# Two-layer transformer trunk: gated feed-forwards, attention mixers, RMS norms, 512 tokens

A Trainium2 kernel in Tile, and a series of changes to it. Each change is traced through the code, then its result is given.

`WeightStream` loads weight pieces by DMA into two `raw` slots and splits each on ACT and DVE into `hi` and `lo` parts, so that `product` forms each product from three matmuls in PSUM. In the mixers, projection groups run on PE while `Interleave` resumes generator tasks (head norms, rotary products, scores, transposes, value products) between their matmuls and after them. A task is resumed when its counted tokens are free and the modelled `Clock` says that its operands are ready, or when a forced step picks it among those whose tokens are free. The code's order under `tc.manual_schedule()` therefore follows from that modelled clock, while Tile provides slots and semaphores. `Last` gathers the final squares, spreads the reciprocal root over partitions with a matmul by `ones`, scales `X` and stores it.

## The inputs

The reference program's inputs, by name, type and shape:

~~~text
x_prompt: float32 [1, 256, 1024]
x_sample: float32 [1, 256, 1024]
ffn1_norm: float32 [2, 1024]
ffn1_w_gate: float32 [2, 1024, 2816]
ffn1_w_up: float32 [2, 1024, 2816]
ffn1_w_down: float32 [2, 2816, 1024]
mix_norm: float32 [2, 1024]
ab_w_in: float32 [1, 1024, 3072]
ab_w_out: float32 [1, 1024, 1024]
a_q_norm: float32 [1, 64]
a_k_norm: float32 [1, 64]
a_lambda_q1: float32 [1, 64]
a_lambda_k1: float32 [1, 64]
a_lambda_q2: float32 [1, 64]
a_lambda_k2: float32 [1, 64]
a_sub_norm: float32 [1, 128]
b_q_norm: float32 [1, 64]
b_k_norm: float32 [1, 64]
b_rpb: float32 [1, 8, 15, 31]
c_w_in: float32 [1, 1024, 1536]
c_w_out: float32 [1, 1024, 1024]
c_q_norm: float32 [1, 64]
c_k_norm: float32 [1, 64]
ffn2_norm: float32 [2, 1024]
ffn2_w_gate: float32 [2, 1024, 2816]
ffn2_w_up: float32 [2, 1024, 2816]
ffn2_w_down: float32 [2, 2816, 1024]
final_norm: float32 [2, 1024]
~~~

## The kernel

This version passes the check below. Parts that the changes do not touch are left out, as marked.

~~~python
import math
from contextlib import ExitStack
import concourse.bass as bass
import concourse.tile as tile
from concourse import mybir
from concourse._compat import with_exitstack
F32 = mybir.dt.float32
F32R = mybir.dt.float32r
AF = mybir.ActivationFunctionType
ALU = mybir.AluOpType
AX = mybir.AxisListType
PSUM = bass.MemoryType.PSUM
P = 128
D = 1024
KC = D // P
T = 512
DFF = 2816
NFC = DFF // P
NH = 2
HF = NFC // NH
EPS = 1e-6
LAMBDA_INIT = 0.8 - 0.6 * math.exp(-0.3 * 0)
STAGES = 6
CST = {}
# ... lines 25 to 29 left out
NCST = _n
NPER = CST["lam"][0]
SIGNAL = 0.13
BANKS = {"acc": 3, "sc": 2, "tr": 2, "pv": 1}
class Clock:
    def __init__(self):
        self.t = {"pe": 0.0, "act": 0.0, "dve": 0.0, "pool": 0.0}
        self.at = {}
        self.used = {}
        self.rings = {}
    def spans(self, ap):
        pitch = max(ap.ap[0][0], 1)
        lo = ap.offset % pitch
        hi = lo + sum(st * (n - 1) for st, n in ap.ap[1:])
        name = ap.tensor.name
        return [(name, b) for b in range(lo // 128, hi // 128 + 1)]
    def ready(self, *waits):
        t = 0.0
        for w in waits:
            if isinstance(w, tuple):
                key, n = w
                last = self.rings.get(key, [])[-BANKS[key]:]
                last = last[:max(0, n - (BANKS[key] - len(last)))]
                t = max([t] + [self.used.get(name, 0.0) for name in last])
            else:
                t = max([t] + [self.at.get(k, (0.0, None))[0] for k in self.spans(w)])
        return t
    def alloc(self, t, key, bufs):
        ring = self.rings.setdefault(key, [])
        name = t.tensor.name
# ... lines 60 to 62 left out
        return t
    def issue(self, eng, cost, outs, ins):
        start = self.t[eng]
        for ap in outs + ins:
# ... lines 67 to 77 left out
class Engine:
    def __init__(self, clock, name, eng):
        self.clock = clock
        self.name = name
        self.eng = eng
    def cost(self, op, out, ins, kw):
        psum = any(a.space == PSUM for a in ins)
        n = 1
        for d in out.shape[1:]:
            n *= d
        if self.name == "pe":
            if op == "transpose":
                return 0.109
            k = 4 if kw["rhs"].dtype == F32 else 1
            return k * max(n, 64) / (2390 if out.shape[0] > 64 else 4500)
        if self.name == "act":
            return (0.05 if psum else 0.093) + n / 1200 + 0.09 * sum(hasattr(v, "tensor") for k, v in kw.items() if k != "in_")
        if self.name == "pool":
            return 0.3 + 0.17 * n
        if op == "tensor_scalar":
            return 0.07 + 0.06 * (len(ins) > 1) + n / (960 if psum else 1920)
        return 0.07 + 0.06 * (op == "scalar_tensor_tensor") + n / 960
    def __getattr__(self, op):
        f = getattr(self.eng, op)
        def call(*args, **kw):
            outs = [args[0]] + ([kw["accum_out"]] if "accum_out" in kw else [])
            ins = [a for a in args[1:] if hasattr(a, "tensor")]
            ins += [a for k, a in kw.items() if hasattr(a, "tensor") and k != "accum_out"]
            size = ins[0] if op == "tensor_reduce" else args[0]
            self.clock.issue(self.name, self.cost(op, size, ins, kw), outs, ins)
            return f(*args, **kw)
        return call
class WeightStream:
    def __init__(self, nc, A, V, clock, raw_pool, pool, pieces):
        self.nc = nc
        self.A = A
        self.V = V
        self.clock = clock
        self.raw_pool = raw_pool
        self.pool = pool
        self.pieces = pieces
        self.raw = {}
        self.ready = {}
        self.n_dma = 0
        self.n_split = 0
        self.n_use = 0
        self.col = 0
    def load_to(self, i):
        while self.n_dma <= min(i, len(self.pieces) - 1):
            src = self.pieces[self.n_dma]
            n = src.shape[1]
            t = self.raw_pool.tile([P, 2048], F32, tag="raw", name=f"raw{self.n_dma}")
# ... lines 130 to 132 left out
    def load_parts(self, n):
        src = self.pieces[0].rearrange("p (g k f) -> p g k f", g=2, k=n)
        t = self.raw_pool.tile([P, 2048], F32, tag="raw", name="raw0")
# ... lines 136 to 140 left out
    def split_part(self, n, i):
        t, _ = self.raw[0]
        if i == 0:
            hi = self.clock.alloc(self.pool.tile([P, 2048], F32R, tag="wh", name="wh0"), "wh", 3)
            lo = self.clock.alloc(self.pool.tile([P, 2048], F32R, tag="wl", name="wl0"), "wl", 3)
# ... lines 146 to 150 left out
    def split_some(self, i, cols):
# ... lines 152 to 156 left out
        if self.col == 0:
            hi = self.clock.alloc(self.pool.tile([P, 2048], F32R, tag="wh", name=f"wh{k}"), "wh", 3)
            lo = self.clock.alloc(self.pool.tile([P, 2048], F32R, tag="wl", name=f"wl{k}"), "wl", 3)
            self.ready[k] = (hi, lo)
        hi, lo = self.ready[k]
        c = slice(self.col, min(self.col + cols, n))
        self.A.activation(hi[:, c], t[:, c], AF.Copy)
        self.V.tensor_tensor(lo[:, c], t[:, c], hi[:, c].bitcast(F32), ALU.subtract)
        self.col += cols
        if self.col >= n:
            self.col = 0
            self.n_split += 1
            del self.raw[k]
        return True
    def pump(self, i, slices):
        parts = 0
        if self.n_split <= self.n_use:
            parts = -(-(2048 - self.col) // 512)
        if parts >= slices - 2 or max(self.clock.t["act"], self.clock.t["dve"]) <= self.clock.t["pe"]:
            self.split_some(i, 512)
    def split_to(self, i):
        while self.split_some(i, 2048):
            pass
# ... lines 180 to 186 left out
def hybrid_trunk_kernel(ctx, tc, x, cst, wgu1, wd1, wgu2, wd2, win_ab, wout_ab, win_c, wout_c, ali, nab, y):
    nc = tc.nc
    clock = Clock()
    V = Engine(clock, "dve", nc.vector)
    A = Engine(clock, "act", nc.scalar)
    G = Engine(clock, "pool", nc.gpsimd)
    PE = Engine(clock, "pe", nc.tensor)
    per = ctx.enter_context(tc.tile_pool(name="per", bufs=1))
    rawp = ctx.enter_context(tc.tile_pool(name="rawp", bufs=2))
    wp = ctx.enter_context(tc.tile_pool(name="wp", bufs=3))
    sm = ctx.enter_context(tc.tile_pool(name="sm", bufs=4))
    acc_p = ctx.enter_context(tc.tile_pool(name="acc_p", bufs=BANKS["acc"], space=PSUM))
    sc_p = ctx.enter_context(tc.tile_pool(name="sc_p", bufs=BANKS["sc"], space=PSUM))
    tr_p = ctx.enter_context(tc.tile_pool(name="tr_p", bufs=BANKS["tr"], space=PSUM))
    pv_p = ctx.enter_context(tc.tile_pool(name="pv_p", bufs=BANKS["pv"], space=PSUM))
    ctx.enter_context(tc.manual_schedule())
    def acc(name):
        return clock.alloc(acc_p.tile([P, T], F32, tag="acc", name=name), "acc", BANKS["acc"])
    def trp(name):
        return clock.alloc(tr_p.tile([P, T], F32, tag="tr", name=name), "tr", BANKS["tr"])
    def scp(name):
        return clock.alloc(sc_p.tile([P, T], F32, tag="sc", name=name), "sc", BANKS["sc"])
    def pvp(name):
        return clock.alloc(pv_p.tile([P, T], F32, tag="pv", name=name), "pv", BANKS["pv"])
    def small(w, name):
        return sm.tile([P, 8], F32, tag=name, name=name)[:, :w]
    pieces = []
    for l in range(2):
        for h in range(NH):
            pieces += [wgu1[l, h * HF + f] for f in range(HF)]
            pieces += [wd1[l, h, d] for d in range(KC)]
        if l == 0:
            pieces += [win_ab[i] for i in range(12)] + [wout_ab[i] for i in range(4)]
        else:
            pieces += [win_c[i] for i in range(6)] + [wout_c[i] for i in range(4)]
        for h in range(NH):
            pieces += [wgu2[l, h * HF + f] for f in range(HF)]
            pieces += [wd2[l, h, d] for d in range(KC)]
    ws = WeightStream(nc, A, V, clock, rawp, wp, pieces)
    cs = per.tile([P, NPER], F32, name="cs")
    nc.sync.dma_start(cs, cst[:, :NPER])
    X = per.tile([P, KC, T], F32, name="X")
    first = ws.load_parts(KC // 2)
    for c in range(KC):
        nc.sync.dma_start(X[:, c, :], x[c])
# ... lines 232 to 237 left out
    ident = C("ident")
    def gain(norm, l, c):
        j = (norm * 2 + l) * KC + c
        return C("gain", j, j + 1)
    ones = per.tile([P, P], F32, name="ones")
    V.memset(ones, 1.0)
    mhalf = per.tile([P, 16], F32, name="mhalf")
# ... lines 245 to 249 left out
    def pow_rsqrt(out, var):
        G.tensor_tensor(out, var, mhalf[:, :out.shape[1]], ALU.pow)
    class Norm:
        def __init__(self, gains, finals=None):
            self.gains = gains
            self.finals = finals
        def feed(self, c):
            self.feed_split(c)
            self.feed_squares(c, V)
        def feed_split(self, c):
            if c == 0:
                self.hi = per.tile([P, KC, T], F32R, tag="xh", name="xh")
                self.lo = per.tile([P, KC, T], F32R, tag="xl", name="xl")
                self.sums = [per.tile([P, T], F32, tag=f"sum{i}", name=f"sum{i}")
# ... lines 264 to 268 left out
        def feed_squares(self, c, adder, tag="sq"):
            for i, s in enumerate(self.sums):
# ... lines 271 to 273 left out
                else:
                    q = per.tile([P, T], F32, tag=tag, name="sq")
                    A.activation(q, X[:, c], AF.Square, scale=sc)
                    adder.tensor_tensor(s, s, q, ALU.add)
        def stats(self):
            ps = pvp("stat")
            n = len(self.sums)
            for i, s in enumerate(self.sums):
                for j in range(4):
                    PE.matmul(ps[:, 4 * i + j:4 * i + j + 1], lhsT=s[:, j * P:(j + 1) * P], rhs=ones[:, 0:1],
                              start=True, stop=True)
            m = small(4, "m")
            V.tensor_scalar(m, ps[:, 0:4], 1.0 / D, EPS, op0=ALU.mult, op1=ALU.add)
            self.r = per.tile([P, 4], F32, tag="r", name="r")
            pow_rsqrt(self.r, m)
            self.s = self.r
            if n == 2:
                r2 = small(4, "r2")
                V.tensor_tensor(r2, self.r, self.r, ALU.mult)
                m2 = small(4, "m2")
                V.scalar_tensor_tensor(m2, in0=ps[:, 4:8], scalar=1.0 / D, in1=r2, op0=ALU.mult, op1=ALU.mult)
                m3 = small(4, "m3")
                V.tensor_scalar(m3, m2, 1.0, EPS, op0=ALU.mult, op1=ALU.add)
                q2 = small(4, "q2")
                pow_rsqrt(q2, m3)
                self.s = per.tile([P, 4], F32, tag="s", name="s")
                V.tensor_tensor(self.s, q2, self.r, ALU.mult)
        def spread(self, r, pool, tag):
            return self.spread_done(self.spread_start(r), pool, tag)
        def spread_start(self, r):
            dg = per.tile([P, 4, P], F32, tag="sq", name="dg")
            V.tensor_tensor(dg, ident.unsqueeze(1).to_broadcast([P, 4, P]),
                            r.unsqueeze(2).to_broadcast([P, 4, P]), ALU.mult)
            return dg
        def spread_done(self, dg, pool, tag):
            ps = pvp("bc")
            PE.matmul(ps, lhsT=ones, rhs=dg.rearrange("p a b -> p (a b)"), start=True, stop=True)
            out = pool.tile([P, T], F32, tag=tag, name=tag, bufs=1)
            V.tensor_copy(out, ps)
            return out
    def product(ps, terms, first=True, last=True):
        n = len(terms)
        for i, (wh, wl, xh, xl) in enumerate(terms):
            PE.matmul(ps, lhsT=wh, rhs=xh, start=(first and i == 0), stop=False)
            PE.matmul(ps, lhsT=wh, rhs=xl, start=False, stop=False)
            PE.matmul(ps, lhsT=wl, rhs=xh, start=False, stop=(last and i == n - 1))
    def product_t(ps, terms, first=True, last=True):
        n = len(terms)
        for i, (xh, xl, wh, wl) in enumerate(terms):
# ... lines 323 to 325 left out
    def ffn(norm, nxt, boundary=None, start=False):
        with tc.tile_pool(name="ffn", bufs=2, reuse_waits="tile") as fp:
            S = None
            for h in range(NH):
                acts = []
                held = []
                for f in range(HF):
# ... lines 333 to 341 left out
                    for g, k in order:
# ... lines 343 to 353 left out
                        if spread:
                            S = norm.spread_done(dg, fp, "S")
# ... lines 356 to 358 left out
                        gs = fp.tile([P, T], F32, tag="gs", name="gs")
                        V.tensor_tensor(gs, gate, S, ALU.mult)
                        sg = fp.tile([P, T], F32, tag="sg", name="sg")
                        A.activation(sg, gs, AF.Silu)
                        us = fp.tile([P, T], F32, tag="us", name="us")
                        V.tensor_tensor(us, up, S, ALU.mult)
                        a32 = fp.tile([P, T], F32, tag="a32", name="a32")
                        V.tensor_tensor(a32, sg, us, ALU.mult)
                        ah = fp.tile([P, T], F32R, tag="ah", name="ah", bufs=HF + 3)
                        al = fp.tile([P, T], F32R, tag="al", name="al", bufs=HF + 3)
# ... lines 369 to 375 left out
                    if boundary is not None and h == 0:
                        if f == 0:
                            dg = norm.spread_start(norm.r)
                        if f == 1:
                            R = norm.spread_done(dg, fp, "R")
# ... lines 381 to 388 left out
                for d in range(KC):
                    wh, wl = ws.next()
                    wh = wh[:, :HF * P].rearrange("p (f d) -> p f d", f=HF)
                    wl = wl[:, :HF * P].rearrange("p (f d) -> p f d", f=HF)
                    ps = acc("dn")
                    product(ps, [(wh[:, f], wl[:, f], acts[f][0], acts[f][1]) for f in range(HF)])
                    V.scalar_tensor_tensor(X[:, d], in0=ps, scalar=0.5, in1=X[:, d], op0=ALU.mult, op1=ALU.add)
                    if h == NH - 1:
                        nxt.feed(d)
    class Last:
        def __init__(self, gains):
            self.gains = gains
            self.sq = {}
            self.s = per.tile([P, T], F32, tag="sum0", name="lsum")
        def feed(self, d):
            if d == 0:
                A.activation(self.s, X[:, d], AF.Square)
            else:
                q = per.tile([P, T], F32, tag="sq", name="sq")
                A.activation(q, X[:, d], AF.Square)
                V.tensor_tensor(self.s, self.s, q, ALU.add)
            A.activation(X[:, d], X[:, d], AF.Identity, scale=self.gains[d])
        def part(self, d, cols):
            if d not in self.sq:
                self.sq[d] = per.tile([P, T], F32, tag=("sq", "sum1")[d % 2], name="sq")
            A.activation(self.sq[d][:, cols], X[:, d, cols], AF.Square)
            A.activation(X[:, d, cols], X[:, d, cols], AF.Identity, scale=self.gains[d])
        def sums(self, cols, early=True, late=True):
            n = (cols.stop - cols.start) // P
            if early:
                self.ps = [scp("stat") for _ in range(n)]
            terms = [self.s, self.sq[KC - 2]] * early + [self.sq[d] for d in (KC - 1,) if late]
            for j in range(n):
                for q in terms:
                    PE.matmul(self.ps[j][:, 0:1], lhsT=q[:, cols.start + j * P:cols.start + (j + 1) * P],
                              rhs=ones[:, 0:1], start=(q is self.s), stop=(q is self.sq.get(KC - 1)))
        def mean(self, cols):
            n = (cols.stop - cols.start) // P
            m = small(n, "m")
            for j in range(n):
                V.tensor_scalar(m[:, j:j + 1], self.ps[j][:, 0:1], 1.0 / D, EPS, op0=ALU.mult, op1=ALU.add)
            self.r = small(n, "r2")
            pow_rsqrt(self.r, m)
        def spread_start(self, cols):
            n = (cols.stop - cols.start) // P
            self.dg = self.pool.tile([P, 4, P], F32, tag="gs", name="dg")[:, :n]
            V.tensor_tensor(self.dg, ident.unsqueeze(1).to_broadcast([P, n, P]),
                            self.r.unsqueeze(2).to_broadcast([P, n, P]), ALU.mult)
        def spread(self, cols):
            n = cols.stop - cols.start
            self.R = trp("bc")[:, :n]
            PE.matmul(self.R, lhsT=ones, rhs=self.dg.rearrange("p a b -> p (a b)"), start=True, stop=True)
        def put(self, cols, c0, c1):
            n = cols.stop - cols.start
            V.tensor_tensor(X[:, c0:c1, cols], X[:, c0:c1, cols],
                            self.R.unsqueeze(1).to_broadcast([P, c1 - c0, n]), ALU.mult)
            nc.sync.dma_start(y[c0:c1, :, cols].rearrange("c p t -> p c t"), X[:, c0:c1, cols])
    def down_last(acts, last):
        def weights():
            w = ws.next()
            return [a[:, :HF * P].rearrange("p (f d) -> p f d", f=HF) for a in w]
        def term(w, f, cols):
            return [(w[0][:, f], w[1][:, f], acts[f][0][:, cols], acts[f][1][:, cols])]
        def add(d, ps, cols):
            V.scalar_tensor_tensor(X[:, d, cols], in0=ps, scalar=0.5, in1=X[:, d, cols], op0=ALU.mult, op1=ALU.add)
        every = slice(0, T)
        for d in range(KC - 2):
            w = weights()
            ps = acc("dn")
            for f in range(HF):
                product(ps, term(w, f, every), f == 0, f == HF - 1)
            add(d, ps, every)
            last.feed(d)
        w = [weights(), weights()]
        a, b = slice(0, 256), slice(256, T)
        after = {
            (b, 0, 3): [(last.sums, a), (last.mean, a), (last.spread_start, a)],
            (b, 0, HF - 1): [(last.spread, a)] + [(last.put, a, c, c + 2) for c in range(0, KC, 2)],
            (b, 1, 6): [(last.sums, b, True, False)],
            (b, 1, HF - 1): [(last.sums, b, False), (last.mean, b), (last.spread_start, b), (last.spread, b)]
                            + [(last.put, b, c, c + 2) for c in range(0, KC, 2)],
        }
        for cols in (a, b):
            for j in range(2):
                ps = acc("dn")[:, :cols.stop - cols.start]
                for f in range(HF):
                    product(ps, term(w[j], f, cols), f == 0, f == HF - 1)
                    if f == HF - 1:
                        add(KC - 2 + j, ps, cols)
                        last.part(KC - 2 + j, cols)
                    for do, *args in after.get((cols, j, f), []):
                        do(*args)
    class Interleave:
        def __init__(self, **buffers):
            self.free = buffers
            self.tasks = []
        def take(self, *names):
            for n in names:
                self.free[n] -= 1
                assert self.free[n] >= 0, n
        def give(self, *names):
            for n in names:
                self.free[n] += 1
        def add(self, gen):
            t = [gen, None, None, None]
            self.tasks.append(t)
            self.run(t)
        def run(self, t):
            r = next(t[0], None)
            if r is None:
                self.tasks.remove(t)
            else:
                t[1:] = r
        def can(self, t):
            return all(self.free[n] > 0 for n in t[2])
        def step(self, force=False):
            for t in [t for t in self.tasks if not t[3]]:
                if self.can(t) and clock.ready(*t[1]) <= max(clock.t["dve"], clock.t["pe"]) + 0.3:
                    self.run(t)
            able = [t for t in self.tasks if self.can(t)]
            for t in able:
                if t[3] and clock.ready(*t[1]) <= clock.t["pe"] + 0.1:
                    self.run(t)
                    return True
            if force:
                assert able, "no task can run"
                self.run(min(able, key=lambda t: clock.ready(*t[1])))
                return True
            return False
        def need(self, name):
            while self.free[name] <= 0:
                self.step(True)
    def in_proj_group(norm, w, req, stats, il):
        wh, wl = w
        wh = wh.rearrange("p (k n) -> p k n", k=KC)
        wl = wl.rearrange("p (k n) -> p k n", k=KC)
        il.need("acc")
        ps = acc("ip")
        for j in range(2):
            t = 2 * req + j
            cols = slice(t * P, (t + 1) * P)
            for k in range(KC):
                product_t(ps[:, j * 256:(j + 1) * 256], [(norm.hi[:, k, cols], norm.lo[:, k, cols], wh[:, k], wl[:, k])],
                          k == 0, k == KC - 1)
                if k % 4 == 3:
                    ws.pump(ws.n_use + 1, 8 - (4 * req + 2 * j + k // 4))
                    if not (j == 1 and k == KC - 1):
                        il.step()
        if stats:
            norm.stats()
        return ps
    def out_proj(merged, nxt, il, korder):
        class Out:
            def __init__(self, d, w):
                self.d = d
                self.w = [a.rearrange("p (d k n) -> p d k n", d=2, k=KC) for a in w]
                self.ps = None
                self.left = list(korder)
            def bank(self):
                if not il.tasks:
                    return True
                return il.free["acc"] > 0 and clock.ready(("acc", 1)) <= clock.t["pe"]
            def some(self, n):
                done = 0
                while done < n and self.left and merged.ready(self.left[0]) and (self.ps is not None or self.bank()):
                    k = self.left.pop(0)
                    if self.ps is None:
                        il.need("acc")
                        il.take("acc")
                        self.ps = acc("op")
                    wh, wl = self.w
                    j = self.d % 2
                    product(self.ps, [(wh[:, j, k], wl[:, j, k], merged.hi[:, k], merged.lo[:, k])],
                            k == korder[0], not self.left)
                    done += 1
                if done and not self.left:
                    il.give("acc")
                    V.tensor_tensor(X[:, self.d], self.ps, X[:, self.d], ALU.add)
                    nxt.feed(self.d)
                return done
        w0 = ws.next(0)
        w1 = ws.next(0)
        outs = [Out(0, w0), Out(1, w0), Out(2, w1)]
        while il.tasks:
            ws.pump(ws.n_use, 100)
            if not il.step():
                for o in outs:
                    if o.some(2):
                        break
                else:
                    il.step(True)
        ws.split_to(ws.n_use)
        for i, o in enumerate(outs):
            o.some(KC)
            if i == 1:
                ws.split_to(ws.n_use + 1)
        Out(3, w1).some(KC)
        for dp in range(2, 4):
            w = ws.next()
            for j in range(2):
                Out(2 * dp + j, w).some(KC)
    def put_split(h, l, ps, scale=None):
        if scale is None:
            A.activation(h, ps, AF.Copy)
# ... lines 593 to 596 left out
    class Merged:
        def __init__(self, pool, il):
            self.il = il
            self.hi = pool.tile([P, KC, T], F32R, name="mh", bufs=1)
            self.lo = pool.tile([P, KC, T], F32R, name="ml", bufs=1)
            self.have = set()
        def ready(self, c):
            if not {(c, 0), (c, 1)} <= self.have:
                return False
            return not self.il.tasks or clock.ready(self.lo[:, c]) <= clock.t["pe"] + 0.1
        def put(self, c, req, ps, scale=None):
            cols = slice(req * 256, (req + 1) * 256)
            self.have.add((c, req))
            put_split(self.hi[:, c, cols], self.lo[:, c, cols], ps, scale)
    def scores(il, q, k, pool, bias, scale=None):
# ... lines 612 to 618 left out
        e = pool.tile([P, 2, 2, 256], F32, tag="e", name="e")
# ... lines 620 to 637 left out
        return e, sums
    def inverse(sums):
        rec = small(4, "rec")
        V.reciprocal(rec, sums)
        return rec
    def evacuate(out, ps):
        if clock.t["act"] <= clock.t["dve"]:
            A.activation(out, ps, AF.Copy)
        else:
            V.tensor_copy(out, ps)
    def transpose_probs(p, pool):
        tp = trp("pt")
        for kt in range(2):
            for qt in range(2):
                PE.transpose(tp[:, kt * 256 + qt * P:kt * 256 + (qt + 1) * P], p[:, qt, kt * P:(kt + 1) * P], ident)
        return tp
    def pair_unit(il, e, sums, pool, pt_bufs, values, put, needs=()):
        yield [sums], [], False
        rec = inverse(sums)
        for j in range(2):
            for qt in range(2):
                i = 2 * j + qt
                V.tensor_scalar(e[:, j, qt], e[:, j, qt], rec[:, i:i + 1], None, op0=ALU.mult)
        yield [e, ("tr", 2)], ["PT2"], True
        pts = []
        il.take("PT2")
        for j in range(2):
            tp = transpose_probs(e[:, j], pool)
            pt = pool.tile([P, 2, 256], F32, tag="PT", name="PT", bufs=pt_bufs)
            evacuate(pt.rearrange("p a b -> p (a b)"), tp)
            pts.append(pt)
        il.give("e")
        yield pts + [("pv", 1)], ["pv", *needs], True
        pv = pvp("pv")
        for kt in range(2):
            for j in range(2):
                PE.matmul(pv[64 * j:64 * j + 64, :256], lhsT=values(kt, j), rhs=pts[j][:, kt], start=(kt == 0),
                          stop=(kt == 1), skip_group_check=True)
        il.give("PT2")
        put(pv[:, :256])
    def head_norms(norm, ps, req):
        sq = per.tile([P, T], F32, tag="sq", name="hsq")
        for j in range(2):
            t = 2 * req + j
            cols = slice(j * 256, (j + 1) * 256)
            A.activation(sq[:, cols], ps[:, cols], AF.Square, scale=norm.r[:, t:t + 1])
        yield [sq], [], False
        ss = small(8, "ss")
        V.tensor_reduce(ss, sq.rearrange("p (a d) -> p a d", d=64), AX.X, ALU.add)
        ms = small(8, "ms")
        V.tensor_scalar(ms, ss, 1.0 / 64, EPS, op0=ALU.mult, op1=ALU.add)
        rs = small(8, "rs")
        pow_rsqrt(rs, ms)
        return rs
    def scaled(norm, rs, req):
        out = small(8, "rt")
        V.tensor_tensor(out.rearrange("p (t a) -> p t a", t=2), rs.rearrange("p (t a) -> p t a", t=2),
                        norm.r[:, 2 * req:2 * req + 2].unsqueeze(2).to_broadcast([P, 2, 4]), ALU.mult)
        return out
    def mixer_ab(norm, nxt):
        with tc.tile_pool(name="ab", bufs=2, reuse_waits="tile") as ap:
            il = Interleave(acc=3, T=2, qkT=2, e=2, PT=8, PT2=4, o=2, pv=1, va0=0, va1=0)
            merged = Merged(ap, il)
            V_ = {}
            tabs = {}
            lamc = per.tile([P, T], F32, tag="sq", name="lamc")[:, :256]
            nc.sync.dma_start(lamc, cst[:, NPER:NPER + 256])
            lamp = ap.tile([P, 2, 64], F32, tag="o", name="lamp", bufs=2)
            lamv = lamc.rearrange("p (a b d) -> p a b d", a=2, b=2)
            V.tensor_tensor(lamp, lamv[:, :, 0], lamv[:, :, 1], ALU.mult)
            lams = ap.tile([P, 2], F32, name="lams", bufs=1)
            V.tensor_reduce(lams, lamp, AX.X, ALU.add)
            lame = ap.tile([P, 2], F32, name="lame", bufs=1)
            A.activation(lame, lams, AF.Exp)
            coef = ap.tile([P, 4], F32, name="coef", bufs=1)
            V.memset(coef, 1.0)
            nl = ap.tile([P, 1], F32, name="nl", bufs=1)
# ... lines 715 to 717 left out
            asub = ap.tile([P, 1], F32, name="asub", bufs=1)
            V.tensor_scalar(asub, C("asub"), 1.0 - LAMBDA_INIT, None, op0=ALU.mult)
            qk = ap.tile([P, 4], F32, name="qkg", bufs=1)
# ... lines 721 to 723 left out
            def load_tab(key, src):
                t = ap.tile([P, 2, 256], F32, tag="tab", name="tab", bufs=4)
                nc.sync.dma_start(t, src)
                tabs[key] = t
            def v_group(ps, req, half, name):
                if name not in V_:
                    V_[name] = ap.tile([P, 4, 512], F32, tag="V", name=name, bufs=1)
                for j in range(2):
                    t = 2 * req + j
                    A.activation(V_[name][:, t, half * 256:(half + 1) * 256], ps[:, j * 256:(j + 1) * 256],
                                 AF.Identity, scale=norm.r[:, t:t + 1])
            def qk_prepare(ps, req, gq, unit):
                il.take("acc")
                rs = yield from head_norms(norm, ps, req)
                yield [rs], ["T"], False
                il.take("T")
                il.give("acc")
                rs = scaled(norm, rs, req)
                tt = ap.tile([P, 512], F32, tag="T", name="T")
                V.tensor_tensor(tt.rearrange("p (a d) -> p a d", d=64), ps.rearrange("p (a d) -> p a d", d=64),
                                rs.unsqueeze(2).to_broadcast([P, 8, 64]), ALU.mult)
                yield [tt, ("tr", 1)], ["qkT"], True
                il.take("qkT")
                tp = trp("qkt")
                for j in range(2):
                    for b in range(2):
                        PE.transpose(tp[:, b * 256 + j * P:b * 256 + (j + 1) * P],
                                     tt[:, j * 256 + b * P:j * 256 + (b + 1) * P], ident)
                qkh = ap.tile([P, 2, 256], F32R, tag="qkh", name="qkh", bufs=2)
                qkl = ap.tile([P, 2, 256], F32R, tag="qkl", name="qkl", bufs=2)
                for b in range(2):
                    put_split(qkh[:, b], qkl[:, b], tp[:, b * 256:(b + 1) * 256], qk[:, gq + b:gq + b + 1])
                il.give("T")
                yield [qkl, ("sc", 2)], ["e"], True
                yield from unit((qkh[:, 0], qkl[:, 0]), (qkh[:, 1], qkl[:, 1]), req)
            def na_unit(hp):
                def run(q, k, req):
                    e, sums = scores(il, q, k, ap, lambda j, qt: tabs["n", 2 * hp + j][:, qt])
                    il.give("qkT")
                    yield from pair_unit(
                        il, e, sums, ap, 8,
                        lambda kt, j: V_["vb"][:, 2 * req + kt, (2 * hp + j) * 64:(2 * hp + j + 1) * 64],
                        lambda ps: merged.put(4 + hp, req, ps))
                return run
            def diff_unit(h):
                def run(q, k, req):
                    e, sums = scores(il, q, k, ap, lambda j, qt: tabs["d", h][:, qt])
                    il.give("qkT")
                    yield [sums], [], False
                    cf = small(4, "cf")
                    V.tensor_tensor(cf, inverse(sums), coef, ALU.mult)
                    for qt in range(2):
                        V.tensor_scalar(e[:, 1, qt], e[:, 1, qt], cf[:, 2 + qt:3 + qt], None, op0=ALU.mult)
                        V.scalar_tensor_tensor(e[:, 0, qt], in0=e[:, 0, qt], scalar=cf[:, qt:qt + 1],
                                               in1=e[:, 1, qt], op0=ALU.mult, op1=ALU.add)
                    yield [e, ("tr", 1)], ["PT"], True
                    il.take("PT")
                    tp = transpose_probs(e[:, 0], ap)
                    pt = ap.tile([P, 2, 256], F32, tag="PT", name="PT", bufs=8)
                    evacuate(pt.rearrange("p a b -> p (a b)"), tp)
                    il.give("e")
                    yield [pt, ("pv", 1)], ["o", "pv", f"va{req}"], True
                    il.take("o", "pv")
                    pv = pvp("pv")
                    for qt in range(2):
                        for kt in range(2):
                            PE.matmul(pv[:, qt * P:(qt + 1) * P], lhsT=pt[:, kt, qt * P:(qt + 1) * P],
                                      rhs=V_["va"][:, 2 * req + kt, h * P:(h + 1) * P],
                                      start=(kt == 0), stop=(kt == 1))
                    il.give("PT")
                    ss = small(2, "oss")
                    o = ap.tile([P, 2, P], F32, tag="o", name="o", bufs=2)
                    for qt in range(2):
                        A.activation(o[:, qt], pv[:, qt * P:(qt + 1) * P], AF.Square, accum_out=ss[:, qt:qt + 1])
                    ms = small(2, "oms")
                    V.tensor_scalar(ms, ss, 1.0 / P, EPS, op0=ALU.mult, op1=ALU.add)
                    rs = small(2, "ors")
                    pow_rsqrt(rs, ms)
                    yield [rs], [], False
                    for qt in range(2):
                        V.tensor_scalar(o[:, qt], pv[:, qt * P:(qt + 1) * P], rs[:, qt:qt + 1], None, op0=ALU.mult)
                    il.give("pv")
                    yield [o, ("tr", 1)], [], True
                    tp = trp("ot")
                    for qt in range(2):
                        PE.transpose(tp[:, qt * P:(qt + 1) * P], o[:, qt], ident)
                    il.give("o")
                    merged.put(h, req, tp[:, :256], asub)
                return run
            for i in range(12):
# ... lines 814 to 822 left out
                for req in range(2):
# ... lines 824 to 826 left out
                    elif i < 10:
                        unit, g = (na_unit(i - 2), 2) if i < 6 else (diff_unit(i - 6), 0)
                        il.add(qk_prepare(ps, req, g, unit))
                    else:
                        v_group(ps, req, i - 10, "va")
                        if i == 11:
                            il.give(f"va{req}")
                    il.step()
            out_proj(merged, nxt, il, [4, 5, 6, 7, 0, 1, 2, 3])
    def mixer_c(norm, nxt):
        with tc.tile_pool(name="cc", bufs=2, reuse_waits="tile") as ap:
            il = Interleave(acc=3, T=2, qT=2, e=2, PT2=2, pv=1, k0=0, k1=0, v0=0, v1=0)
            merged = Merged(ap, il)
            vt = ap.tile([P, 4, 256], F32, name="cv", bufs=1)
            kTh = ap.tile([P, 4, T], F32R, name="kTh", bufs=1)
            kTl = ap.tile([P, 4, T], F32R, name="kTl", bufs=1)
            rope = {}
            o0, o1 = CST["cq"][0], NCST
            ropec = ap.tile([P, o1 - o0], F32, name="ropec", bufs=1)
# ... lines 846 to 849 left out
            for nm in ("cq", "ck"):
                rc = ap.tile([P, 2, 64], F32, name=nm + "c", bufs=1)
                rsn = ap.tile([P, 2, 64], F32, name=nm + "s", bufs=1)
                cosv = RC("cos").rearrange("p (t d) -> p t d", t=2)
                sinv = RC("sin").rearrange("p (t d) -> p t d", t=2)
                V.tensor_tensor(rc, cosv, RC(nm).unsqueeze(1).to_broadcast([P, 2, 64]), ALU.mult)
                V.tensor_tensor(rsn, sinv, RC(nm + "s").unsqueeze(1).to_broadcast([P, 2, 64]), ALU.mult)
                rope[nm] = (rc, rsn)
            def roped(ps, req, nm, buffer):
                il.take("acc")
                rs = yield from head_norms(norm, ps, req)
                while il.free[buffer] <= 0:
                    yield [], [buffer], False
                il.take(buffer)
                rc, rsn = rope[nm]
                a = ap.tile([P, 512], F32, tag="ra", name="ra")
                b = ap.tile([P, 512], F32, tag="rb", name="rb", bufs=1)
                for j in range(2):
                    pj, aj, bj = [w[:, j * 256:(j + 1) * 256].rearrange("p (h d) -> p h d", d=64) for w in (ps, a, b)]
                    V.tensor_tensor(aj, pj, rc[:, j].unsqueeze(1).to_broadcast([P, 4, 64]), ALU.mult)
                    for s in range(2):
                        V.tensor_tensor(bj[:, :, 32 * s:32 * s + 32], pj[:, :, 32 - 32 * s:64 - 32 * s],
                                        rsn[:, j, 32 * s:32 * s + 32].unsqueeze(1).to_broadcast([P, 4, 32]),
                                        ALU.mult)
                il.give("acc")
                V.tensor_tensor(a, a, b, ALU.add)
                yield [rs], [], False
                return a, scaled(norm, rs, req)
            def k_prepare(ps, req):
                a, rs = yield from roped(ps, req, "ck", "e")
                kd = ap.tile([P, 2, 4, 2, 64], F32, tag="e", name="kd")
                for j in range(2):
                    for s in range(2):
                        V.tensor_tensor(kd[:, j, :, s], a[:, j * 256:(j + 1) * 256].rearrange("p (h d) -> p h d", d=64),
                                        rs[:, 4 * j:4 * j + 4].unsqueeze(2).to_broadcast([P, 4, 64]), ALU.mult)
                yield [kd, ("tr", 2)], [], True
                for half in range(2):
                    tp = trp("kt")
                    for g in range(2):
                        for j in range(2):
                            PE.transpose(tp[:, g * 256 + j * P:g * 256 + (j + 1) * P],
                                         kd[:, j, 2 * half + g].rearrange("p s d -> p (s d)"), ident)
                    cols = slice(req * 256, (req + 1) * 256)
                    put_split(kTh[:, 2 * half:2 * half + 2, cols], kTl[:, 2 * half:2 * half + 2, cols],
                              tp.rearrange("p (g q) -> p g q", g=2))
                il.give("e", f"k{req}")
            def q_prepare(ps, req, kv):
                a, rs = yield from roped(ps, req, "cq", "T")
                yield [a, ("tr", 1)], ["qT"], True
                il.take("qT")
                tp = trp("qt")
                for b in range(2):
                    for j in range(2):
                        PE.transpose(tp[:, b * 256 + j * P:b * 256 + (j + 1) * P],
                                     a[:, j * 256 + b * P:j * 256 + (b + 1) * P], ident)
                qTh = ap.tile([P, 2, 256], F32R, tag="qTh", name="qTh", bufs=2)
                qTl = ap.tile([P, 2, 256], F32R, tag="qTl", name="qTl", bufs=2)
                put_split(qTh.rearrange("p a b -> p (a b)"), qTl.rearrange("p a b -> p (a b)"), tp, 0.125)
                il.give("T")
                yield [qTl, ("sc", 2)], ["e", f"k{req}"], True
                il.add(unit((qTh[:, 0], qTl[:, 0]), 0, req, kv, rs))
                yield [("sc", 2)], ["e"], True
                yield from unit((qTh[:, 1], qTl[:, 1]), 1, req, kv, rs)
            def unit(q, b, req, kv, rs):
                e, sums = scores(il, q, [a[:, kv, req * 256:(req + 1) * 256] for a in (kTh, kTl)], ap, None,
                                 rs.rearrange("p (q b j) -> p b j q", q=2, b=2)[:, b])
# ... lines 916 to 920 left out
            for i in range(6):
                w = ws.next(0)
                for req in range(2):
# ... lines 924 to 926 left out
                    elif i == 2:
                        for j in range(2):
                            t = 2 * req + j
                            A.activation(vt[:, t], ps[:, j * 256:(j + 1) * 256], AF.Identity,
                                         scale=norm.r[:, t:t + 1])
                        il.give(f"v{req}")
                    else:
                        il.add(q_prepare(ps, req, 0 if i == 1 else i - 2))
                    il.step()
            out_proj(merged, nxt, il, list(range(KC)))
    def gains(norm, l):
        return [gain(norm, l, c) for c in range(KC)]
    comb = per.tile([P, KC], F32, name="comb")
    g0 = CST["gain"][0]
# ... lines 941 to 974 left out
def kernel(**inputs):
# ... lines 976 to 991 left out
    def out_proj(w):
        w = w.reshape(KC, P, 4, 2, P)
        return con(w.transpose(2, 1, 3, 0, 4)).reshape(4, P, 2 * KC * P)
# ... lines 995 to 1019 left out
    cos = np.tile(np.cos(ang).astype(f32).reshape(256, 1, 32), (1, 2, 1)).reshape(256, 64)
    sn = np.sin(ang).astype(f32).reshape(256, 32)
    sin = np.concatenate([-sn, sn], 1)
    def tok(t):
        return con(t.reshape(2, P, 64).transpose(1, 0, 2)).reshape(P, 128)
    def rows(v):
        return np.broadcast_to(v[None, :], (P, v.shape[0]))
# ... lines 1027 to 1029 left out
    parts = {
# ... lines 1031 to 1033 left out
        "qk": np.stack([np.tile(a[k][0], 2) for k in ("a_q_norm", "a_k_norm", "b_q_norm", "b_k_norm")], 1),
# ... lines 1035 to 1048 left out
    args = [nc.dram_tensor(k, v.shape, F32, kind="ExternalInput").ap() for k, v in arrays.items()]
    args.append(nc.dram_tensor("y", (KC, P, T), F32, kind="ExternalOutput").ap())
# ... lines 1051 to 1056 left out
~~~

## The check

Each version is built for the chip and then run in the instruction-level simulator with its race detector on. The run must end, and the outputs must be finite and agree with the reference within bounds. A version can fail by a data race (a PSUM bank conflict among them), a semaphore race, a deadlock, NaN or inf, wrong values, a read of memory that it has not written, or a refusal by the build. The simulator fills memory that was never written with NaN and refuses most reads of bytes that still belong to an earlier tile. Tile gives a tile its slot at its first write; tiles of one tag take their slots in the order in which the code first writes them, while other ready work may be reordered; a deadlock over slots is found when the kernel is built.

## Change 1, to the kernel above

~~~diff
--- before.py
+++ after.py
@@ -108,10 +108,11 @@
             return f(*args, **kw)
         return call
 class WeightStream:
-    def __init__(self, nc, A, V, clock, raw_pool, pool, pieces):
+    def __init__(self, nc, A, V, G, clock, raw_pool, pool, pieces):
         self.nc = nc
         self.A = A
         self.V = V
+        self.G = G
         self.clock = clock
         self.raw_pool = raw_pool
         self.pool = pool
@@ -161,7 +162,10 @@
         hi, lo = self.ready[k]
         c = slice(self.col, min(self.col + cols, n))
         self.A.activation(hi[:, c], t[:, c], AF.Copy)
-        self.V.tensor_tensor(lo[:, c], t[:, c], hi[:, c].bitcast(F32), ALU.subtract)
+        eng = self.V
+        if cols == 512 and self.clock.t["pool"] <= max(self.clock.t["dve"], self.clock.t["act"]):
+            eng = self.G
+        eng.tensor_tensor(lo[:, c], t[:, c], hi[:, c].bitcast(F32), ALU.subtract)
         self.col += cols
         if self.col >= n:
             self.col = 0
@@ -222,7 +226,7 @@
         for h in range(NH):
             pieces += [wgu2[l, h * HF + f] for f in range(HF)]
             pieces += [wd2[l, h, d] for d in range(KC)]
-    ws = WeightStream(nc, A, V, clock, rawp, wp, pieces)
+    ws = WeightStream(nc, A, V, G, clock, rawp, wp, pieces)
     cs = per.tile([P, NPER], F32, name="cs")
     nc.sync.dma_start(cs, cst[:, :NPER])
     X = per.tile([P, KC, T], F32, name="X")
@@ -398,7 +402,6 @@
     class Last:
         def __init__(self, gains):
             self.gains = gains
-            self.sq = {}
             self.s = per.tile([P, T], F32, tag="sum0", name="lsum")
         def feed(self, d):
             if d == 0:
@@ -409,24 +412,18 @@
                 V.tensor_tensor(self.s, self.s, q, ALU.add)
             A.activation(X[:, d], X[:, d], AF.Identity, scale=self.gains[d])
         def part(self, d, cols):
-            if d not in self.sq:
-                self.sq[d] = per.tile([P, T], F32, tag=("sq", "sum1")[d % 2], name="sq")
-            A.activation(self.sq[d][:, cols], X[:, d, cols], AF.Square)
+            q = per.tile([P, T], F32, tag="sq", name="sq")[:, cols]
+            A.activation(q, X[:, d, cols], AF.Square)
+            V.tensor_tensor(self.s[:, cols], self.s[:, cols], q, ALU.add)
             A.activation(X[:, d, cols], X[:, d, cols], AF.Identity, scale=self.gains[d])
-        def sums(self, cols, early=True, late=True):
-            n = (cols.stop - cols.start) // P
-            if early:
-                self.ps = [scp("stat") for _ in range(n)]
-            terms = [self.s, self.sq[KC - 2]] * early + [self.sq[d] for d in (KC - 1,) if late]
-            for j in range(n):
-                for q in terms:
-                    PE.matmul(self.ps[j][:, 0:1], lhsT=q[:, cols.start + j * P:cols.start + (j + 1) * P],
-                              rhs=ones[:, 0:1], start=(q is self.s), stop=(q is self.sq.get(KC - 1)))
         def mean(self, cols):
             n = (cols.stop - cols.start) // P
+            ps = scp("stat")
+            for j in range(n):
+                PE.matmul(ps[:, j:j + 1], lhsT=self.s[:, cols.start + j * P:cols.start + (j + 1) * P],
+                          rhs=ones[:, 0:1], start=True, stop=True)
             m = small(n, "m")
-            for j in range(n):
-                V.tensor_scalar(m[:, j:j + 1], self.ps[j][:, 0:1], 1.0 / D, EPS, op0=ALU.mult, op1=ALU.add)
+            V.tensor_scalar(m, ps[:, :n], 1.0 / D, EPS, op0=ALU.mult, op1=ALU.add)
             self.r = small(n, "r2")
             pow_rsqrt(self.r, m)
         def spread_start(self, cols):
@@ -462,10 +459,9 @@
         w = [weights(), weights()]
         a, b = slice(0, 256), slice(256, T)
         after = {
-            (b, 0, 3): [(last.sums, a), (last.mean, a), (last.spread_start, a)],
+            (b, 0, 3): [(last.mean, a), (last.spread_start, a)],
             (b, 0, HF - 1): [(last.spread, a)] + [(last.put, a, c, c + 2) for c in range(0, KC, 2)],
-            (b, 1, 6): [(last.sums, b, True, False)],
-            (b, 1, HF - 1): [(last.sums, b, False), (last.mean, b), (last.spread_start, b), (last.spread, b)]
+            (b, 1, HF - 1): [(last.mean, b), (last.spread_start, b), (last.spread, b)]
                             + [(last.put, b, c, c + 2) for c in range(0, KC, 2)],
         }
         for cols in (a, b):
~~~

The change lets `split_some` issue 512-column `lo` subtractions on GpSimd when the modelled Pool clock allows, and makes `Last` add the last two chunks' squares into `self.s` with one matmul per column. Two things are to be checked: whether the issue order that follows from the modelled Pool time reads each `hsq` before the next `sq` tile is written, and whether `self.s[:, cols]` is complete when `mean` reads it.

`tensor_reduce`, the only reader of `hsq`, stands before `pow_rsqrt(rs, ms)`, so freeing the `sq` slot needs no later Pool result. `self.s` gets six squares in `feed` and two in `part`, and `mean` follows both parts of its range, so all `KC` are in it.

A 512-column subtraction costs `0.3 + 0.17 * n`, 87.34 modelled µs. The `hsq` squares wait for `norm.r` from Pool, so ACT's clock then stands past Pool's and the next split goes to `G`. A `req` 1 group reaches `slices` 2 and 1, where `pump` always calls `split_some`: one split goes to `G`, the next to `V`, lifting DVE's clock past `hsq`. Both `k_prepare` tasks resume, queue `rs` behind the long operation, write `ra` and stop at `yield [rs], [], False`.

Two `e` tokens let them fill both `ra` slots. `q_prepare` takes a free `T` and writes a third `ra` on `V`. The `kd` products that free the first stand later in that strict FIFO: deadlock, with `lo` subtractions that free `raw` behind it.

Verdict: it deadlocks.

Result: the version deadlocked.

~~~text
DeadlockException: Deadlock detected!
Tile raw135_9998 (needed by I-9999, InstDMACopy from kernel.py::131) is waiting for a slot of tag 'raw' of pool 'rawp' (bufs=2); all of that tag's slots are held by raw133_9782, raw134_9843.
Tile ra_10058 (needed by I-10060, InstTensorTensor from kernel.py::108) is waiting for a slot of tag 'ra' (without tag= or offset=, a tile's tag is its name) of pool 'cc' (bufs=2); all of that tag's slots are held by ra_9974, ra_9989.
If the tiles on a line above must be live at the same time, raise bufs= for their tag or give some of them another tag.
  line 1047, in kernel: with tile.TileContext(nc) as tc:
~~~

## Change 2, to the kernel above

This one passes the check and is taken as given; a later change starts from it.

~~~diff
--- before.py
+++ after.py
@@ -93,7 +93,7 @@
         if self.name == "act":
             return (0.05 if psum else 0.093) + n / 1200 + 0.09 * sum(hasattr(v, "tensor") for k, v in kw.items() if k != "in_")
         if self.name == "pool":
-            return 0.3 + 0.17 * n
+            return 0.3 + 0.17 * n if n <= 16 else 0.1 + n / 450
         if op == "tensor_scalar":
             return 0.07 + 0.06 * (len(ins) > 1) + n / (960 if psum else 1920)
         return 0.07 + 0.06 * (op == "scalar_tensor_tensor") + n / 960
@@ -108,10 +108,11 @@
             return f(*args, **kw)
         return call
 class WeightStream:
-    def __init__(self, nc, A, V, clock, raw_pool, pool, pieces):
+    def __init__(self, nc, A, V, G, clock, raw_pool, pool, pieces):
         self.nc = nc
         self.A = A
         self.V = V
+        self.G = G
         self.clock = clock
         self.raw_pool = raw_pool
         self.pool = pool
@@ -161,7 +162,10 @@
         hi, lo = self.ready[k]
         c = slice(self.col, min(self.col + cols, n))
         self.A.activation(hi[:, c], t[:, c], AF.Copy)
-        self.V.tensor_tensor(lo[:, c], t[:, c], hi[:, c].bitcast(F32), ALU.subtract)
+        eng = self.V
+        if cols == 512 and self.clock.t["pool"] <= max(self.clock.t["dve"], self.clock.t["act"]):
+            eng = self.G
+        eng.tensor_tensor(lo[:, c], t[:, c], hi[:, c].bitcast(F32), ALU.subtract)
         self.col += cols
         if self.col >= n:
             self.col = 0
@@ -222,7 +226,7 @@
         for h in range(NH):
             pieces += [wgu2[l, h * HF + f] for f in range(HF)]
             pieces += [wd2[l, h, d] for d in range(KC)]
-    ws = WeightStream(nc, A, V, clock, rawp, wp, pieces)
+    ws = WeightStream(nc, A, V, G, clock, rawp, wp, pieces)
     cs = per.tile([P, NPER], F32, name="cs")
     nc.sync.dma_start(cs, cst[:, :NPER])
     X = per.tile([P, KC, T], F32, name="X")
@@ -398,7 +402,6 @@
     class Last:
         def __init__(self, gains):
             self.gains = gains
-            self.sq = {}
             self.s = per.tile([P, T], F32, tag="sum0", name="lsum")
         def feed(self, d):
             if d == 0:
@@ -409,24 +412,18 @@
                 V.tensor_tensor(self.s, self.s, q, ALU.add)
             A.activation(X[:, d], X[:, d], AF.Identity, scale=self.gains[d])
         def part(self, d, cols):
-            if d not in self.sq:
-                self.sq[d] = per.tile([P, T], F32, tag=("sq", "sum1")[d % 2], name="sq")
-            A.activation(self.sq[d][:, cols], X[:, d, cols], AF.Square)
+            q = per.tile([P, T], F32, tag="sq", name="sq")[:, cols]
+            A.activation(q, X[:, d, cols], AF.Square)
+            V.tensor_tensor(self.s[:, cols], self.s[:, cols], q, ALU.add)
             A.activation(X[:, d, cols], X[:, d, cols], AF.Identity, scale=self.gains[d])
-        def sums(self, cols, early=True, late=True):
-            n = (cols.stop - cols.start) // P
-            if early:
-                self.ps = [scp("stat") for _ in range(n)]
-            terms = [self.s, self.sq[KC - 2]] * early + [self.sq[d] for d in (KC - 1,) if late]
-            for j in range(n):
-                for q in terms:
-                    PE.matmul(self.ps[j][:, 0:1], lhsT=q[:, cols.start + j * P:cols.start + (j + 1) * P],
-                              rhs=ones[:, 0:1], start=(q is self.s), stop=(q is self.sq.get(KC - 1)))
         def mean(self, cols):
             n = (cols.stop - cols.start) // P
+            ps = scp("stat")
+            for j in range(n):
+                PE.matmul(ps[:, j:j + 1], lhsT=self.s[:, cols.start + j * P:cols.start + (j + 1) * P],
+                          rhs=ones[:, 0:1], start=True, stop=True)
             m = small(n, "m")
-            for j in range(n):
-                V.tensor_scalar(m[:, j:j + 1], self.ps[j][:, 0:1], 1.0 / D, EPS, op0=ALU.mult, op1=ALU.add)
+            V.tensor_scalar(m, ps[:, :n], 1.0 / D, EPS, op0=ALU.mult, op1=ALU.add)
             self.r = small(n, "r2")
             pow_rsqrt(self.r, m)
         def spread_start(self, cols):
@@ -462,10 +459,9 @@
         w = [weights(), weights()]
         a, b = slice(0, 256), slice(256, T)
         after = {
-            (b, 0, 3): [(last.sums, a), (last.mean, a), (last.spread_start, a)],
+            (b, 0, 3): [(last.mean, a), (last.spread_start, a)],
             (b, 0, HF - 1): [(last.spread, a)] + [(last.put, a, c, c + 2) for c in range(0, KC, 2)],
-            (b, 1, 6): [(last.sums, b, True, False)],
-            (b, 1, HF - 1): [(last.sums, b, False), (last.mean, b), (last.spread_start, b), (last.spread, b)]
+            (b, 1, HF - 1): [(last.mean, b), (last.spread_start, b), (last.spread, b)]
                             + [(last.put, b, c, c + 2) for c in range(0, KC, 2)],
         }
         for cols in (a, b):
~~~

## Change 3, to the kernel above

~~~diff
--- before.py
+++ after.py
@@ -413,20 +413,18 @@
                 self.sq[d] = per.tile([P, T], F32, tag=("sq", "sum1")[d % 2], name="sq")
             A.activation(self.sq[d][:, cols], X[:, d, cols], AF.Square)
             A.activation(X[:, d, cols], X[:, d, cols], AF.Identity, scale=self.gains[d])
-        def sums(self, cols, early=True, late=True):
+        def sums(self, cols, terms):
             n = (cols.stop - cols.start) // P
-            if early:
-                self.ps = [scp("stat") for _ in range(n)]
-            terms = [self.s, self.sq[KC - 2]] * early + [self.sq[d] for d in (KC - 1,) if late]
-            for j in range(n):
-                for q in terms:
-                    PE.matmul(self.ps[j][:, 0:1], lhsT=q[:, cols.start + j * P:cols.start + (j + 1) * P],
-                              rhs=ones[:, 0:1], start=(q is self.s), stop=(q is self.sq.get(KC - 1)))
+            if self.s in terms:
+                self.ps = pvp("stat")
+            for q in terms:
+                for j in range(n):
+                    PE.matmul(self.ps[:, j:j + 1], lhsT=q[:, cols.start + j * P:cols.start + (j + 1) * P],
+                              rhs=ones[:, 0:1], start=(q is self.s), stop=(q is self.sq[KC - 1]), skip_group_check=True)
         def mean(self, cols):
             n = (cols.stop - cols.start) // P
             m = small(n, "m")
-            for j in range(n):
-                V.tensor_scalar(m[:, j:j + 1], self.ps[j][:, 0:1], 1.0 / D, EPS, op0=ALU.mult, op1=ALU.add)
+            V.tensor_scalar(m, self.ps[:, :n], 1.0 / D, EPS, op0=ALU.mult, op1=ALU.add)
             self.r = small(n, "r2")
             pow_rsqrt(self.r, m)
         def spread_start(self, cols):
@@ -460,15 +458,17 @@
             add(d, ps, every)
             last.feed(d)
         w = [weights(), weights()]
-        a, b = slice(0, 256), slice(256, T)
+        a, b, c = slice(0, 256), slice(256, 384), slice(384, T)
         after = {
-            (b, 0, 3): [(last.sums, a), (last.mean, a), (last.spread_start, a)],
-            (b, 0, HF - 1): [(last.spread, a)] + [(last.put, a, c, c + 2) for c in range(0, KC, 2)],
-            (b, 1, 6): [(last.sums, b, True, False)],
-            (b, 1, HF - 1): [(last.sums, b, False), (last.mean, b), (last.spread_start, b), (last.spread, b)]
-                            + [(last.put, b, c, c + 2) for c in range(0, KC, 2)],
+            (b, 0, 7): [(last.sums, a, "all"), (last.mean, a), (last.spread_start, a)],
+            (b, 1, 10): [(last.spread, a), (last.put, a, 0, 2), (last.put, a, 2, 4)],
+            (c, 0, 5): [(last.sums, b, "all"), (last.mean, b), (last.put, a, 4, 6), (last.spread_start, b)],
+            (c, 0, 10): [(last.put, a, 6, 8)],
+            (c, 1, 6): [(last.spread, b), (last.sums, c, "early")],
+            (c, 1, 10): [(last.put, b, 0, 4), (last.sums, c, "late"), (last.mean, c), (last.put, b, 4, 8),
+                         (last.spread_start, c), (last.spread, c), (last.put, c, 0, 4), (last.put, c, 4, 8)],
         }
-        for cols in (a, b):
+        for cols in (a, b, c):
             for j in range(2):
                 ps = acc("dn")[:, :cols.stop - cols.start]
                 for f in range(HF):
@@ -477,6 +477,9 @@
                         add(KC - 2 + j, ps, cols)
                         last.part(KC - 2 + j, cols)
                     for do, *args in after.get((cols, j, f), []):
+                        if do == last.sums:
+                            q = [last.s, last.sq[KC - 2], last.sq[KC - 1]] if args[1] != "early" else [last.s, last.sq[KC - 2]]
+                            args[1] = q[2:] if args[1] == "late" else q
                         do(*args)
     class Interleave:
         def __init__(self, **buffers):
~~~

The change splits the final tokens into three column ranges, gathers their statistics in columns of one `pv` bank with term-outer matmuls, and rearranges the `after` steps. Two things are to be checked: whether every column of `self.ps` accumulates all its terms under the `start` flags issued in that bank, and whether `self.r`, `self.dg` and `self.R` belong to the columns that each `put` scales.

Each column of `self.ps` takes three terms. The loop has terms outside and columns inside, and `start=(q is self.s)` is set for every `j`. The Trainium skill's PSUM page states that such a matmul clears the written bits of its whole 2 KiB bank on the quadrants it writes, here all four. Range `a` has n = 2: the start for column 1 clears column 0's bit, so `self.sq[KC - 2]` overwrites column 0 and `self.sq[KC - 1]` adds to that. Column 0 loses `self.s`, six of eight squares. Ranges `b` and `c` have one column and one start each.

`put` reads `self.R`. `spread` sets it for `a` at `(b, 1, 10)`, for `b` at `(c, 1, 6)` and for `c` after the last `put` of `b`; the puts of `a` end at `(c, 0, 10)`. Each `spread_start` uses its own range's `r` and precedes the next `mean`, so ranges match.

Tokens 0 to 127 are therefore scaled by a root over two chunks instead of eight: wrong values.

Verdict: it gives wrong values.

Result: the version gave wrong values.

~~~text
output 0 (1, 256, 1024): relative error 7.115e-01 (under 2e-2 is asked for); farthest at (0, 20, 600): 8.099396705627441 for 3.7192695140838623
output 1 (1, 256, 1024): relative error 5.755e-05 (under 2e-2 is asked for); farthest at (0, 171, 215): 0.2912055552005768 for 0.29192689061164856
~~~

## Change 4, on top of change 2

This one passes the check and is taken as given; later changes start from it.

~~~diff
--- before.py
+++ after.py
@@ -30,6 +30,7 @@
 NCST = _n
 NPER = CST["lam"][0]
 SIGNAL = 0.13
+SLACK = 0.8
 BANKS = {"acc": 3, "sc": 2, "tr": 2, "pv": 1}
 class Clock:
     def __init__(self):
@@ -498,9 +499,11 @@
         def can(self, t):
             return all(self.free[n] > 0 for n in t[2])
         def step(self, force=False):
-            for t in [t for t in self.tasks if not t[3]]:
-                if self.can(t) and clock.ready(*t[1]) <= max(clock.t["dve"], clock.t["pe"]) + 0.3:
-                    self.run(t)
+            for t in sorted([t for t in self.tasks if not t[3]], key=lambda t: t[3] is None):
+                busy = clock.t["dve"] - clock.t["pe"]
+                if self.can(t) and clock.ready(*t[1]) <= clock.t["pe"] + max(busy, 0) + 0.3:
+                    if t[3] is False or busy <= SLACK:
+                        self.run(t)
             able = [t for t in self.tasks if self.can(t)]
             for t in able:
                 if t[3] and clock.ready(*t[1]) <= clock.t["pe"] + 0.1:
@@ -511,6 +514,9 @@
                 self.run(min(able, key=lambda t: clock.ready(*t[1])))
                 return True
             return False
+        def steps(self):
+            while self.step():
+                pass
         def need(self, name):
             while self.free[name] <= 0:
                 self.step(True)
@@ -529,7 +535,7 @@
                 if k % 4 == 3:
                     ws.pump(ws.n_use + 1, 8 - (4 * req + 2 * j + k // 4))
                     if not (j == 1 and k == KC - 1):
-                        il.step()
+                        il.steps()
         if stats:
             norm.stats()
         return ps
@@ -641,6 +647,11 @@
             A.activation(out, ps, AF.Copy)
         else:
             V.tensor_copy(out, ps)
+    def times(out, x, scale):
+        if clock.t["act"] + 0.4 < clock.t["dve"] + 0.27:
+            A.activation(out, x, AF.Identity, scale=scale)
+        else:
+            V.tensor_scalar(out, x, scale, None, op0=ALU.mult)
     def transpose_probs(p, pool):
         tp = trp("pt")
         for kt in range(2):
@@ -653,7 +664,7 @@
         for j in range(2):
             for qt in range(2):
                 i = 2 * j + qt
-                V.tensor_scalar(e[:, j, qt], e[:, j, qt], rec[:, i:i + 1], None, op0=ALU.mult)
+                times(e[:, j, qt], e[:, j, qt], rec[:, i:i + 1])
         yield [e, ("tr", 2)], ["PT2"], True
         pts = []
         il.take("PT2")
@@ -677,7 +688,7 @@
             t = 2 * req + j
             cols = slice(j * 256, (j + 1) * 256)
             A.activation(sq[:, cols], ps[:, cols], AF.Square, scale=norm.r[:, t:t + 1])
-        yield [sq], [], False
+        yield [sq], [], None
         ss = small(8, "ss")
         V.tensor_reduce(ss, sq.rearrange("p (a d) -> p a d", d=64), AX.X, ALU.add)
         ms = small(8, "ms")
@@ -731,7 +742,7 @@
             def qk_prepare(ps, req, gq, unit):
                 il.take("acc")
                 rs = yield from head_norms(norm, ps, req)
-                yield [rs], ["T"], False
+                yield [rs], ["T"], None
                 il.take("T")
                 il.give("acc")
                 rs = scaled(norm, rs, req)
@@ -827,7 +838,7 @@
                         v_group(ps, req, i - 10, "va")
                         if i == 11:
                             il.give(f"va{req}")
-                    il.step()
+                    il.steps()
             out_proj(merged, nxt, il, [4, 5, 6, 7, 0, 1, 2, 3])
     def mixer_c(norm, nxt):
         with tc.tile_pool(name="cc", bufs=2, reuse_waits="tile") as ap:
@@ -855,21 +866,21 @@
                 il.take("acc")
                 rs = yield from head_norms(norm, ps, req)
                 while il.free[buffer] <= 0:
-                    yield [], [buffer], False
+                    yield [], [buffer], None
                 il.take(buffer)
                 rc, rsn = rope[nm]
                 a = ap.tile([P, 512], F32, tag="ra", name="ra")
                 b = ap.tile([P, 512], F32, tag="rb", name="rb", bufs=1)
-                for j in range(2):
-                    pj, aj, bj = [w[:, j * 256:(j + 1) * 256].rearrange("p (h d) -> p h d", d=64) for w in (ps, a, b)]
-                    V.tensor_tensor(aj, pj, rc[:, j].unsqueeze(1).to_broadcast([P, 4, 64]), ALU.mult)
-                    for s in range(2):
-                        V.tensor_tensor(bj[:, :, 32 * s:32 * s + 32], pj[:, :, 32 - 32 * s:64 - 32 * s],
-                                        rsn[:, j, 32 * s:32 * s + 32].unsqueeze(1).to_broadcast([P, 4, 32]),
-                                        ALU.mult)
+                pv, av, bv = [w.rearrange("p (j h d) -> p j h d", j=2, d=64) for w in (ps, a, b)]
+                V.tensor_tensor(av, pv, rc.unsqueeze(2).to_broadcast([P, 2, 4, 64]), ALU.mult)
+                yield [], [], None
+                for s in range(2):
+                    V.tensor_tensor(bv[:, :, :, 32 * s:32 * s + 32], pv[:, :, :, 32 - 32 * s:64 - 32 * s],
+                                    rsn[:, :, 32 * s:32 * s + 32].unsqueeze(2).to_broadcast([P, 2, 4, 32]),
+                                    ALU.mult)
                 il.give("acc")
-                V.tensor_tensor(a, a, b, ALU.add)
-                yield [rs], [], False
+                (G if clock.t["pool"] <= clock.t["dve"] else V).tensor_tensor(a, a, b, ALU.add)
+                yield [rs], [], None
                 return a, scaled(norm, rs, req)
             def k_prepare(ps, req):
                 a, rs = yield from roped(ps, req, "ck", "e")
@@ -928,7 +939,7 @@
                         il.give(f"v{req}")
                     else:
                         il.add(q_prepare(ps, req, 0 if i == 1 else i - 2))
-                    il.step()
+                    il.steps()
             out_proj(merged, nxt, il, list(range(KC)))
     def gains(norm, l):
         return [gain(norm, l, c) for c in range(KC)]
~~~

## Change 5, on top of change 4

~~~diff
--- before.py
+++ after.py
@@ -682,7 +682,10 @@
                           stop=(kt == 1), skip_group_check=True)
         il.give("PT2")
         put(pv[:, :256])
-    def head_norms(norm, ps, req):
+    def head_norms(il, norm, ps, req):
+        while il.free["sq"] <= 0:
+            yield [], ["sq"], None
+        il.take("sq")
         sq = per.tile([P, T], F32, tag="sq", name="hsq")
         for j in range(2):
             t = 2 * req + j
@@ -691,6 +694,7 @@
         yield [sq], [], None
         ss = small(8, "ss")
         V.tensor_reduce(ss, sq.rearrange("p (a d) -> p a d", d=64), AX.X, ALU.add)
+        il.give("sq")
         ms = small(8, "ms")
         V.tensor_scalar(ms, ss, 1.0 / 64, EPS, op0=ALU.mult, op1=ALU.add)
         rs = small(8, "rs")
@@ -703,7 +707,7 @@
         return out
     def mixer_ab(norm, nxt):
         with tc.tile_pool(name="ab", bufs=2, reuse_waits="tile") as ap:
-            il = Interleave(acc=3, T=2, qkT=2, e=2, PT=8, PT2=4, o=2, pv=1, va0=0, va1=0)
+            il = Interleave(acc=3, sq=1, T=2, qkT=2, e=2, PT=8, PT2=4, o=2, pv=1, va0=0, va1=0)
             merged = Merged(ap, il)
             V_ = {}
             tabs = {}
@@ -741,7 +745,7 @@
                                  AF.Identity, scale=norm.r[:, t:t + 1])
             def qk_prepare(ps, req, gq, unit):
                 il.take("acc")
-                rs = yield from head_norms(norm, ps, req)
+                rs = yield from head_norms(il, norm, ps, req)
                 yield [rs], ["T"], None
                 il.take("T")
                 il.give("acc")
@@ -842,7 +846,7 @@
             out_proj(merged, nxt, il, [4, 5, 6, 7, 0, 1, 2, 3])
     def mixer_c(norm, nxt):
         with tc.tile_pool(name="cc", bufs=2, reuse_waits="tile") as ap:
-            il = Interleave(acc=3, T=2, qT=2, e=2, PT2=2, pv=1, k0=0, k1=0, v0=0, v1=0)
+            il = Interleave(acc=3, sq=1, T=2, qT=2, e=2, PT2=2, pv=1, k0=0, k1=0, v0=0, v1=0)
             merged = Merged(ap, il)
             vt = ap.tile([P, 4, 256], F32, name="cv", bufs=1)
             kTh = ap.tile([P, 4, T], F32R, name="kTh", bufs=1)
@@ -864,7 +868,7 @@
                 rope[nm] = (rc, rsn)
             def roped(ps, req, nm, buffer):
                 il.take("acc")
-                rs = yield from head_norms(norm, ps, req)
+                rs = yield from head_norms(il, norm, ps, req)
                 while il.free[buffer] <= 0:
                     yield [], [buffer], None
                 il.take(buffer)
~~~

The change adds a one-unit `sq` token to both `Interleave` objects, which `head_norms` takes before writing `hsq` and gives back after the reduction. Two things are to be checked: whether no other tile of tag `sq` is first written while a task holds the token, and whether the two `ra` slots suffice for the order in which `k_prepare` and `q_prepare` tasks pass through `roped`.

`head_norms` takes the one `sq` token before it writes `hsq` and gives it back after `tensor_reduce`; a task without it yields unwritten. The holder's wait lists no token, so a forced step can always run it. In and around the mixers the other `sq` tiles are `lamc`, traced before any task, `dg`, made in `ffn`, and the squares of `nxt.feed`. `Out.some` calls that only when `left` is empty, thus when every chunk has both requests in `merged.have`, and each such `put` lies behind a finished `head_norms`. No `sq` write falls inside a hold.

`q_prepare` keeps one of two `T` tokens until its transposes have read `ra`, so these tasks fit two slots. Against them stand the two `k_prepare` tasks of `i` = 0. The first gets eight `il.steps()` visits before any `q_prepare` exists and needs three resumptions; the stable sort visits it first, and `busy <= SLACK` stops every `None` wait alike. Its `rs` is a 1.66 µs pow. The first `q_prepare` cannot take `sq` until the second `k_prepare` has reduced, which puts 2.5 µs of products and reductions on DVE, and its squares take 0.7 µs more on ACT, so `rs` is ready first. The first task's `kd` reads are issued before the third `ra`.

Verdict: it passes the check.

Result: the version passed the check.

## Change 6, on top of change 4

~~~diff
--- before.py
+++ after.py
@@ -30,7 +30,7 @@
 NCST = _n
 NPER = CST["lam"][0]
 SIGNAL = 0.13
-SLACK = 0.8
+SLACK = 0.3
 BANKS = {"acc": 3, "sc": 2, "tr": 2, "pv": 1}
 class Clock:
     def __init__(self):
@@ -682,7 +682,10 @@
                           stop=(kt == 1), skip_group_check=True)
         il.give("PT2")
         put(pv[:, :256])
-    def head_norms(norm, ps, req):
+    def head_norms(il, norm, ps, req):
+        while il.free["sq"] <= 0:
+            yield [], ["sq"], None
+        il.take("sq")
         sq = per.tile([P, T], F32, tag="sq", name="hsq")
         for j in range(2):
             t = 2 * req + j
@@ -691,6 +694,7 @@
         yield [sq], [], None
         ss = small(8, "ss")
         V.tensor_reduce(ss, sq.rearrange("p (a d) -> p a d", d=64), AX.X, ALU.add)
+        il.give("sq")
         ms = small(8, "ms")
         V.tensor_scalar(ms, ss, 1.0 / 64, EPS, op0=ALU.mult, op1=ALU.add)
         rs = small(8, "rs")
@@ -703,7 +707,7 @@
         return out
     def mixer_ab(norm, nxt):
         with tc.tile_pool(name="ab", bufs=2, reuse_waits="tile") as ap:
-            il = Interleave(acc=3, T=2, qkT=2, e=2, PT=8, PT2=4, o=2, pv=1, va0=0, va1=0)
+            il = Interleave(acc=3, sq=1, T=2, qkT=2, e=2, PT=8, PT2=4, o=2, pv=1, va0=0, va1=0)
             merged = Merged(ap, il)
             V_ = {}
             tabs = {}
@@ -741,7 +745,7 @@
                                  AF.Identity, scale=norm.r[:, t:t + 1])
             def qk_prepare(ps, req, gq, unit):
                 il.take("acc")
-                rs = yield from head_norms(norm, ps, req)
+                rs = yield from head_norms(il, norm, ps, req)
                 yield [rs], ["T"], None
                 il.take("T")
                 il.give("acc")
@@ -842,7 +846,7 @@
             out_proj(merged, nxt, il, [4, 5, 6, 7, 0, 1, 2, 3])
     def mixer_c(norm, nxt):
         with tc.tile_pool(name="cc", bufs=2, reuse_waits="tile") as ap:
-            il = Interleave(acc=3, T=2, qT=2, e=2, PT2=2, pv=1, k0=0, k1=0, v0=0, v1=0)
+            il = Interleave(acc=3, sq=1, T=2, qT=2, e=2, PT2=2, pv=1, k0=0, k1=0, v0=0, v1=0)
             merged = Merged(ap, il)
             vt = ap.tile([P, 4, 256], F32, name="cv", bufs=1)
             kTh = ap.tile([P, 4, T], F32R, name="kTh", bufs=1)
@@ -864,7 +868,7 @@
                 rope[nm] = (rc, rsn)
             def roped(ps, req, nm, buffer):
                 il.take("acc")
-                rs = yield from head_norms(norm, ps, req)
+                rs = yield from head_norms(il, norm, ps, req)
                 while il.free[buffer] <= 0:
                     yield [], [buffer], None
                 il.take(buffer)
~~~

The change lowers `SLACK` from 0.8 to 0.3 and makes `head_norms` hold a one-unit `sq` token from before the write of `hsq` until its reduction is issued. Two things are to be checked: whether every `ra` tile's last read is issued before the second later `ra` tile is first written, and whether the token covers every write of tag `sq` between `hsq` and its reduction.

`q_prepare` holds one of two `T` tokens until its transposes have read `ra`, so these tasks alone fit. The two `k_prepare` tasks of `i` = 0 hold `e` instead, which leaves their order against the first `q_prepare`. All three take `acc`, of which there are three, so where `SLACK` lets none run, `il.need("acc")` forces the only able one, the token holder, the first `k_prepare`. It queues `rs`, a 1.66 µs pow, and writes `ra`. The second must reduce before the first `q_prepare` may even square. That puts 2.5 µs of products and reductions on DVE, and the squares take 0.7 µs more on ACT, so `rs` is ready; the stable sort visits the older task first under the same `busy` test. Its `kd` reads precede the third `ra`.

The token is taken before the `hsq` tile and returned after `tensor_reduce`, so no second `hsq` lies between. `lamc` precedes all tasks, `dg` belongs to `ffn`, and in `out_proj` `nxt.feed` runs only once `left` is empty, when every task has left `head_norms`. Each `sq` write in the mixers follows the earlier tile's last read.

Verdict: it passes the check.

Result: the version passed the check.
